# A change to a kernel

A Trainium2 kernel in raw Bass. Each change is traced through the code before it is run; then its result is given, and at the end why.

## The inputs

From the reference program:

~~~python
D_MODEL = 1024
BATCH = 1
SEQ = 256
DEPTH = 2
N_META = 16
BLK = 128
PAD = BLK - N_META
ROPE_THETA = 10000.0
EPS = 1e-6
NEG = -1e30
FOX_HEADS = 8
FOX_DH = 64
MLA_HEADS = 8
MLA_NOPE = 64
MLA_ROPE = 32
MLA_V = 64
MLA_QLORA = 384
MLA_KVLORA = 256
SWA_HEADS = 8
SWA_KV_HEADS = 2
SWA_DH = 64
WINDOW = 128
BRANCH_W = 512
N_BRANCH = 3
SPLIT_SIZES = (
    FOX_HEADS * FOX_DH, FOX_HEADS * FOX_DH, FOX_HEADS * FOX_DH, FOX_HEADS, BRANCH_W,
    MLA_QLORA, MLA_KVLORA, MLA_ROPE, BRANCH_W,
    SWA_HEADS * SWA_DH, SWA_KV_HEADS * SWA_DH, SWA_KV_HEADS * SWA_DH, BRANCH_W,
    N_BRANCH * D_MODEL,
)
N_IN = sum(SPLIT_SIZES)
MIX_W = D_MODEL // 4
N_BRANCH_2 = 4
CHUNK = 64
ROPE_BASE = 10000.0
CONV_K = 4
RET_HEADS = 4
RET_DK = MIX_W // RET_HEADS
RET_DV = MIX_W // RET_HEADS
SSD_HEADS = 4
SSD_P = MIX_W // SSD_HEADS
SSD_N = 128
SSD_GROUPS = 2
SSD_CONV_CH = MIX_W + 2 * SSD_GROUPS * SSD_N
GLA_HEADS = 4
GLA_DK = MIX_W // (2 * GLA_HEADS)
GLA_DV = MIX_W // GLA_HEADS
def setup_inputs(seed=0):
    out = dict(first_inputs(seed))
    for name, value in second_inputs(seed + 1).items():
        if name != "x":
            out[name + "_2"] = value
    return out
def setup_inputs(seed=0):
    import zlib
    import numpy as np
    out = dict(_drawn_inputs(seed))
    spreads = {}
    factors = {'norm_g': 3.106,
     'g_cq': 8.0,
     'g_ckv': 6.299,
     'sinks': 5.607,
     'ret_norm_g_2': 20.437,
     'ssd_conv_b_2': 3.099,
     'ssd_norm_g_2': 11.948,
     'gla_b_alpha_2': 3.5,
     'gla_norm_g_2': 21.0,
     'ml_conv_b_2': 7.532,
     'ml_b_i_2': 64.0,
     'ml_norm_g_2': 22.315,
     'final_norm_g_2': 7.742,
     'ffn_norm_g_2': 6.651}
    for name, (base, spread) in spreads.items():
        noise = np.random.default_rng([zlib.crc32(name.encode()), seed]).standard_normal(out[name].shape)
        drawn = base * np.exp(spread * noise) if base else spread * noise
        out[name] = jnp.asarray(drawn.astype(out[name].dtype))
    for name, factor in factors.items():
        out[name] = (out[name] * factor).astype(out[name].dtype)
    return out
~~~

## The kernel

This version passes the check below. Parts that the changes do not touch are left out, as marked.

~~~python
from contextlib import ExitStack
import numpy as np
import concourse.bass as bass
from concourse import mybir
F32 = mybir.dt.float32
F32R = mybir.dt.float32r
U32 = mybir.dt.uint32
ALU = mybir.AluOpType
ACT = mybir.ActivationFunctionType
AX = mybir.AxisListType
P = 128
D = 1024
KT = D // P
DEPTH = 2
META = 16
SEQ = 256
TA = META + SEQ
EPS = 1e-6
NEG = -1e30
THETA = 10000.0
SLOT = 2080
NSLOT = 4
# ... lines 23 to 28 stand in the diff
EXPERTS = 8
NF = FF // P
CAP = 104
PASSES = -(-SEQ // CAP)
W2B = 384
# ... lines 34 to 38 left out
def constants():
# ... lines 40 to 44 left out
        at = sum(x.shape[1] for x in parts)
# ... lines 46 to 58 left out
    put("ident", np.eye(P, dtype=f))
# ... lines 60 to 69 left out
    for name, window in (("causal", TA), ("band", P)):
        m = np.zeros((P, 0), f)
        for q0, nq in TT:
            rel = (q0 + i)[:, None] - np.arange(q0 + nq)[None, :]
# ... lines 74 to 91 left out
def build(nc, a, consts, out, events):
    ccols, _, c_shared, c_first = constants()
    with ExitStack() as ctx:
# ... lines 95 to 102 left out
        at_tail = -(-(at_ring + first_block + sum(n for _, n in ccols.values()) - c_first + 620) // 8) * 8
# ... lines 104 to 119 left out
        def carve(*shape):
            n = int(np.prod(shape))
            top[0] += n
            first = top[0] - n
            assert top[0] <= limit and (first >= n_low or top[0] <= n_low), (first, n, limit)
            if first < n_low:
                return shaped(mem_low[:, first:top[0]], shape)
            return shaped(mem_high[:, first - n_low:top[0] - n_low], shape)
# ... lines 128 to 136 left out
        def high_places(*shape):
            _, v = carve_both(*shape)
            return v.bitcast(F32), v
        wring, wring_r = zip(*[carve_both(SLOT) for _ in range(NSLOT)])
        hring, hring_r = zip(*[high_places(SLOT) for _ in range(NHIGH)])
# ... lines 142 to 154 left out
        tsc = carve(4, TA)
# ... lines 156 to 158 left out
        def const(name, parts=P):
            at, n = ccols[name]
            if at < c_shared:
                return cs[0:parts, at:at + n]
            if at < c_first:
                return cs1[0:parts, at - c_shared:at - c_shared + n]
            return cs2[0:parts, at - c_first:at - c_first + n]
# ... lines 166 to 172 left out
        vf, vm, vw = carve(3, 512), carve(3, 512), carve(3, P)
        cqkv = gates[:, 0:5, :]
        raw1 = gates_r[:, 16:24, :].bitcast(F32), gates_r[:, 16:24, :], zs_r[:, 0:8, :]
        low_rank = gates_r[:, 5:10, :].bitcast(F32), gates_r[:, 5:10, :], gates_r[:, 10:15, :]
        top[0] = at_sq
        sm = [carve(432) for _ in range(2)]
        ptm = [carve(W2B) for _ in range(2)]
        ptx = [carve(TA) for _ in range(2)]
        assert top[0] <= at_sq + KT * TA
        late = asc.rearrange("p a b -> p (a b)")
        ptm += [late[:, W2B * i:W2B * (i + 1)] for i in range(2)]
        ptx += [late[:, 2 * W2B:2 * W2B + TA], tsc[:, 0, :]]
        top[0] = mark
        T = SEQ
        c_all = sum(n for _, n in ccols.values())
        gates2, gates2_r = carve_both(32, T)
        raw2 = gates2_r[:, 16:24, :].bitcast(F32), gates2_r[:, 16:24, :], gates2_r[:, 24:32, :]
        turned = gates2[:, 0:2, :]
# ... lines 191 to 206 left out
        aw = [carve(W2B) for _ in range(2)]
        seg = [carve(W2B) for _ in range(2)]
        agla = carve(4, W2B)
# ... lines 210 to 215 left out
        lx = [carve(T) for _ in range(2)]
        lq = [carve(T) for _ in range(2)]
        lk = [carve(T) for _ in range(2)]
        o2 = sq[:, :, 0:T]
        ytok = sq.rearrange("p a b -> p (a b)")[:, 0:2 * D].rearrange("p (t d) -> p t d", t=2)
        x2, h2 = x[:, :, META:TA], h[:, :, 0:T]
# ... lines 222 to 235 left out
        raw, raw_r = map(list, zip(*[carve_both(2048) for _ in range(6)]))
        top[0] = mark
        hi_f, hi_r = zip(*[high_places(2048) for _ in range(HI)])
        for _ in range(1):
# ... lines 240 to 244 left out
        for _ in range(1):
# ... lines 246 to 249 left out
        he_f, he_h = zip(*[high_places(KT, CAP) for _ in range(2)])
        he_l = [high_places(KT, CAP)[1] for _ in range(2)]
# ... lines 252 to 255 left out
        pall_f, pall_r = zip(*[high_places(2, CAP) for _ in range(2)])
# ... lines 257 to 267 left out
        banks = [ctx.enter_context(nc.psum_tensor(f"bank{i}", [P, 512], F32)) for i in range(8)]
        ACC = banks[0:2]
        SB = banks[2:4]
        TB = banks[4:6]
        XB = banks[6]
        OB = banks[7]
# ... lines 274 to 280 left out
        def sig(name, *key, by=1):
            s = family(name)
            counts[name] += by
            new[(name, *key)] = counts[name]
            value_of[0] = s, counts[name]
            return s, by
        def at(name, *key):
            return family(name), events.get((name, *key), 1)
# ... lines 289 to 295 left out
        tiles = []
# ... lines 297 to 324 left out
        def pput(name, n):
            pcol[name] = sum(k for _, k in pcol.values()), n
# ... lines 327 to 391 left out
        rope_no = {name: i for i, (name, _) in enumerate(R)}
# ... lines 393 to 397 left out
        def scores2(pe, l, i):
# ... lines 399 to 409 left out
            if m:
                row = (rowa, None, rowm)[m - 1]
                for c, i0 in ((0, 0), (256, P)):
                    ins = pe.matmul(TB[g % 2][:, c:c + T - i0], const("sel", 4)[:, hd * P:(hd + 1) * P],
                                    row[0:4, i0:T], start=True, stop=True)
            ins.then_inc(*sig("s2_full", g))
        def pv2(pe, l, i):
# ... lines 417 to 426 left out
            for bank, lhs in ((OB, lambda t: vtok[:, m, t, 64 * hd:64 * hd + 64]), (XB, lambda t: const("ones")[:, 0:64])):
                if bank is OB or m == 3:
                    for t, c, i0 in ((0, 0, 0), (1, 256, P)):
                        ins = pe.matmul(bank[o0:o0 + 64, i0:T], lhs(t), w[:, c:c + T - i0],
                                        start=(t == 0), stop=(t == 1), skip_group_check=True)
            if hd % 2:
                if m == 3:
                    ins = pe.matmul(XB[:, 256:512], const("selpair", 4)[:, (hd // 2) * P:(hd // 2 + 1) * P],
                                    rowe[0:4, :], start=True, stop=True, skip_group_check=True)
                ins.then_inc(*sig("o2_full", g // 2))
        def levels2(pe, l, n):
# ... lines 438 to 442 left out
            for t in range(2 if n < 8 else 1):
                for hd in range(4):
                    k_, q_ = lk[n % 2][32 * hd:32 * hd + 32, :], lq[n % 2][32 * hd:32 * hd + 32, :]
                    q0 = t * P if n < 8 else P
                    ins = pe.matmul((*SB, *TB)[hd][:, t * P:(t + 1) * P], k_[:, t * P:(t + 1) * P], q_[:, q0:q0 + P],
                                    start=True, stop=True)
            ins.then_inc(*sig("level_full", l, n))
        YB = [*SB, *TB]
        UB = [(XB, OB), (ACC[0], ACC[1])]
        STEPS = [(2 * c, 2) for c in range(10)] + [(20, 1), (21, 1)]
        def up_parts(F, m):
            c, (f0, nf) = next((c, s_) for c, s_ in enumerate(STEPS) if s_[0] <= F < s_[0] + s_[1])
            raw = mring[c % 3][:, 2048 * m:2048 * m + KT * nf * P].rearrange("p (k c) -> p k c", k=KT)
            rest = (v[:, KT * P * m:KT * P * (m + 1)].rearrange("p (k c) -> p k c", k=KT)
                    for v in (*(r_[(splits_before_ffn[0] + F) % NHIGH] for r_ in (hring, hring_r)),
                              wring_r[(chunks_before_ffn[0] + F) % NSLOT]))
            return c, raw[:, :, (F - f0) * P:(F - f0 + 1) * P], *rest
        def mlp(pe, l, total):
# ... lines 461 to 471 left out
            for c, (f0, nf) in enumerate(STEPS):
                for f in range(nf):
                    F = f0 + f
# ... lines 475 to 489 left out
                    for m, k, i in order:
                        if F == 0 and (m, k, i) == (0, 0, 1):
                            total(TB[1], ("ffn", l), sq[:, 0, :], T)
                        _, _, _, high, low = up_parts(F, m)
# ... lines 494 to 501 left out
                            ins.then_inc(*sig(f"up{m}", F))
                if c:
                    down(c - 1)
# ... lines 505 to 524 stand in the diff
            kind, hd = g % 24 // 8, g % 8
            for i in (g, g + 1):
                pe.wait_ge(*at("pt_act", i))
                pe.wait_ge(*at("pt_dve", i))
# ... lines 529 to 538 stand in the diff
        def rope_tile(name):
            return 2 * (name[0] == "rk") + name[2]
        def first_row(l):
            return META if l == DEPTH - 1 else 0
# ... lines 543 to 561 left out
        def moe_pe(pe, gemm, open_group):
# ... lines 563 to 573 left out
            for t in range(2):
                ins = pe.matmul(XB[:, t:t + 1], sq[:, 0, t * P:(t + 1) * P], const("ones")[:, 0:1], start=True, stop=True)
            ins.then_inc(*sig("token_sums", 0))
            for t in range(2):
                for c in range(2):
                    for k in range(4):
                        ins = pe.transpose(YB[2 * t + c][:, k * P:(k + 1) * P], gained(4 * c + k)[:, t * P:(t + 1) * P],
                                           const("ident"))
# ... lines 582 to 585 left out
            gemm(("place", 1), [(const("ones"), sel0), (tri, sel1)], lambda b: b[:, 0:8])
            gemm(("total",), [(const("ones"), sel0), (const("ones"), sel1)], lambda b: b[:, 0:8])
            pe.wait_ge(*evacuated("total"))
            def gather(p, e):
                pe.wait_ge(family("m_pall"), p * EXPERTS + e + 1)
                for j in range(2):
                    for t in range(2):
                        for part in (htok_h, htok_l):
                            ins = pe.matmul((XB, OB)[j][0:CAP, :], pall_r[e % 2][:, t, :], part[:, t, 512 * j:512 * j + 512],
                                            start=(t == 0 and part is htok_h), stop=(t == 1 and part is htok_l))
                    ins.then_inc(family("m_picked"), 1)
            def spread(p, e):
                pe.wait_ge(family("m_picked_out"), p * 2 * EXPERTS + 2 * e + 2)
                for j in range(2):
                    for k in range(4):
                        ins = pe.transpose((XB, OB)[j][:, k * CAP:(k + 1) * CAP],
                                           picked[0:CAP, (4 * j + k) * P:(4 * j + k + 1) * P], const("ident", CAP)[:, 0:CAP])
                    if j:
                        for t in range(2):
                            ins = pe.matmul(OB[0:CAP, 4 * CAP:4 * CAP + 1], pall_f[e % 2][:, t, :],
                                            route[:, 5, 8 * t + e:8 * t + e + 1], start=(t == 0), stop=(t == 1))
                    ins.then_inc(family("m_gathered"), 1)
            def slot_turn(p, e):
                pe.wait_ge(family("m_he"), p * 2 * EXPERTS + min(2 * e + 4, 2 * EXPERTS))
                for t in range(2):
                    ins = pe.transpose(XB[0:CAP, t * P:(t + 1) * P], pall_f[e % 2][:, t, :], const("ident"))
                ins.then_inc(family("m_gt_full"), 1)
            def up(p, g):
# ... lines 614 to 618 left out
                for half in range(2):
                    n = up_tile(g, half)
                    pe.wait_ge(family("m_split"), p * TILES + n + 1)
                    for k in range(4):
                        kk = 4 * half + k
                        for i, (h_, w_) in enumerate(((he_h, hi_r[n % HI]), (he_h, raw_r[n % RAW]), (he_l, hi_r[n % HI]))):
# ... lines 625 to 627 left out
            def turn(p, g):
                pe.wait_ge(family("m_hidden"), p * UPS + g + 1)
                for f in range(2):
                    ins = pe.transpose(TB[g % 2][:, f * CAP:(f + 1) * CAP], act_e[0:CAP, g % 2, f * P:(f + 1) * P],
                                       const("ident", CAP)[:, 0:CAP])
                ins.then_inc(family("m_turned"), 1)
            def down(p, d):
# ... lines 635 to 640 left out
                for f in range(2):
                    for half in range(2):
                        at_ = f * D + 512 * half
                        for i, (a_, w_) in enumerate(((act_h, hi_r[n % HI]), (act_h, raw_r[n % RAW]), (act_l, hi_r[n % HI]))):
# ... lines 645 to 648 left out
            def scatter(p, e, r):
# ... lines 650 to 654 left out
                for j in range(2):
                    for part in (ye_h, ye_l):
                        ins = pe.matmul((XB, OB)[r % 2][:, j * T:(j + 1) * T], part[0:CAP, (2 * r + j) * P:(2 * r + j + 1) * P],
# ... lines 658 to 693 left out
        def moe_act(act):
            A, cp = nc.scalar.activation, nc.scalar.copy
            act.wait_ge(*at("token_sums", 0))
            A(token_root, XB[:, 0:2], ACT.Sqrt, bias=eps[:, 0:1], scale=1.0 / D).then_inc(*sig("token_root", 0))
# ... lines 698 to 705 left out
            def high(p, n):
                act.wait_ge(family(f"m_raw{n % RAW}"), p * (16 * TILES // RAW) + 16 * (n // RAW + 1))
                act.wait_ge(*tile_done(p, n - HI))
                cp(hi_r[n % HI], raw[n % RAW]).then_inc(family("m_high"), 1)
# ... lines 710 to 713 left out
            def picked_out(p, e):
                for j in range(2):
                    act.wait_ge(family("m_picked"), p * 2 * EXPERTS + 2 * e + j + 1)
                    cp(picked[0:CAP, 512 * j:512 * j + 512], (XB, OB)[j][0:CAP, :]).then_inc(family("m_picked_out"), 1)
# ... lines 718 to 722 left out
            def y_high(p, e):
                act.wait_ge(*tile_done(p, down_tile(HALF * e + HALF - 1)))
                for j in range(2):
                    cp(ye_h[0:CAP, 512 * j:512 * j + 512], SB[j][0:CAP, :]).then_inc(family("m_y_high"), 1)
            def body(p):
                for s in range(UPS + 2):
# ... lines 729 to 744 left out
                    if c == 0 and e:
                        act.wait_ge(family("m_gt_full"), p * EXPERTS + e)
                        cp(gt_r[0:CAP, :], XB[0:CAP, 0:T]).then_inc(family("m_gt"), 1)
# ... lines 748 to 751 left out
                    if s >= 2:
                        act.wait_ge(family("m_turned"), p * UPS + s - 1)
                        cp(act_h[:, s % 2, :], TB[s % 2][:, 0:2 * CAP]).then_inc(family("m_act_high"), 1)
# ... lines 755 to 758 left out
        def moe_dve(dve, st):
# ... lines 760 to 840 left out
            def add(p, e, r):
                dve.wait_ge(family("m_scattered"), p * 4 * EXPERTS + 4 * e + r + 1)
                v = x2[:, 2 * r:2 * r + 2, :]
                TTn(v, (XB, OB)[r % 2][:, :].rearrange("p (j c) -> p j c", j=2), v, ALU.add).then_inc(family("m_added"), 1)
            def body(p):
                place(p, 0)
                for s in range(UPS + 2):
# ... lines 848 to 867 left out
                    if s >= 2:
                        dve.wait_ge(family("m_act_high"), p * UPS + s - 1)
                        TTn(act_l[:, s % 2, :], TB[s % 2][:, 0:2 * CAP], act_f[:, s % 2, :], ALU.subtract)\
# ... lines 871 to 890 left out
        def _(pe):
# ... lines 892 to 897 left out
            def gemm(name, mms, out, chunk=None):
                bank = open_group(name)
                for i, (lhsT, rhs) in enumerate(mms):
                    ins = pe.matmul(out(bank), lhsT, rhs, start=(i == 0), stop=(i == len(mms) - 1))
# ... lines 902 to 904 left out
            def chunk(pieces):
# ... lines 906 to 908 left out
                return n, [wring[n % NSLOT][:, o:o + k * c].rearrange("p (k c) -> p k c", k=k) for o, k, c, _ in pieces]
# ... lines 910 to 912 left out
            def split_pieces(src, kt, c, cuts):
                n, first = len(chunks), len(tiles)
                chunks.append([(0, kt, c, src.rearrange("(k p) c -> p k c", p=P))])
                splits.append((n, kt, c, first))
                tiles.extend((len(splits) - 1, c0, c1) for c0, c1 in zip(cuts, cuts[1:]))
                high, low = hring_r[(len(splits) - 1) % NHIGH], wring_r[n % NSLOT]
                return n, first, *(v[:, 0:kt * c].rearrange("p (k c) -> p k c", k=kt) for v in (high, low))
            seen = [-1]
            def gemm3(name, ch, c0, m, operands, out, slots=tuple(range(KT)), key=None, src=(hh, hl)):
# ... lines 922 to 926 left out
                bank = open_group(name)
                kinds = ((high, src[0], "h_high"), (high, src[1], "h_ready"), (low, src[0], None))
                kt = range(len(slots))
                order = [(k, i) for k in kt for i in range(3)]
                if key is not None:
                    order = [(k, i) for k in kt for i in (0, 2)] + [(k, 1) for k in kt]
                for k, i in order:
# ... lines 934 to 937 left out
                    ins = pe.matmul(out(bank), lhsT, rhs, start=((k, i) == order[0]), stop=((k, i) == order[-1]))
# ... lines 939 to 945 left out
            def gemm3_two(names, ch, cols, m, lo, n, key, src=(hh, hl), between=None):
# ... lines 947 to 953 left out
                for part in ((0, 1), (2,)):
                    if part == (2,) and between:
                        between()
                    for name, bank, c0 in zip(names, two, cols):
                        for k in range(KT):
                            for i in part:
# ... lines 960 to 962 left out
                                ins = pe.matmul(bank[0:m, lo:n], w_[:, k, c0:c0 + m], h_[:, k, lo:n],
# ... lines 964 to 973 left out
            def total(bank, key, acc, n):
                pe.wait_ge(*at("squares_added", key, bank is OB))
                pe.matmul(bank[:, 0:n], const("ones"), acc[:, 0:n], start=True, stop=True)\
                    .then_inc(*sig("sum_full", bank is OB, key))
            def feat3(name, ch, c0, m, n, lo=0, **kw):
                gemm3(name, ch, c0, m, lambda w_, h_: (w_, h_[:, lo:n]), lambda b: b[0:m, lo:n], **kw)
            def tok3(name, ch, c0, m, t0, nt, **kw):
                gemm3(name, ch, c0, m, lambda w_, h_: (h_[:, t0:t0 + nt], w_), lambda b: b[0:nt, 0:m], **kw)
# ... lines 982 to 984 left out
            for j in range(KT):
                bank = open_group(("xt", j))
                for t, (t0, nt) in enumerate(TT):
                    ins = pe.transpose(bank[:, t0:t0 + nt], xs[0:nt, t * D + j * P:t * D + (j + 1) * P],
                                       const("ident", nt)[:, 0:nt])
                ins.then_inc(*sig(f"acc_full{j % 2}", "xt", j))
            def rope2(name):
                pe.wait_ge(*evacuated(*name))
                gemm(("rot", *name), [(const("rot64"), asc[:, rope_tile(name), 0:T])], lambda b: b[:, 0:T])
            for l in range(DEPTH):
                win, m0 = a["w_in"], first_row(l)
                ch = split_chunk(win, l, 2056, 2312)
                gemm3_two((("cq", l, 0), ("cq", l, 1)), ch, (0, P), P, m0, TA, ("raw", l), raw1[1:],
                          (lambda: total(XB, ("raw", l), sq[:, 0, :], TA)) if l else None)
                ch = split_chunk(win, l, 2312, 2568)
                feat3(("cq", l, 2), ch, 0, P, TA, lo=m0, src=raw1[1:])
                if l == 0:
                    pe.wait_ge(*at("tables_rest"))
                    total(XB, ("raw", l), sq[:, 0, :], TA)
# ... lines 1004 to 1007 left out
                for nm, lo in (("fq", 0), ("fk", 512)):
# ... lines 1009 to 1013 left out
                    if nm == "fq":
                        ch = split_chunk(win, l, 1536, 1672)
                        feat3(("ff", l), ch, 0, 8, TA)
# ... lines 1017 to 1023 stand in the diff
                    feat3(("z", l, 1 + j), ch, j * P, P, TA, lo=m0)
                ch = split_chunk(win, l, 1928, 2056)
                feat3(("z", l, 3), ch, 0, P, TA, lo=m0)
                for j in range(4):
# ... lines 1028 to 1030 left out
                    if j == 1:
# ... lines 1032 to 1034 left out
                        gemm(("krr", l), [(const("rot32", 32)[:, 0:32], asc[0:32, 3, :])], lambda b: b[0:32, 0:TA])
                        pe.wait_ge(*evacuated("cq", l, 4))
                        least = [eps[:, i:i + 1].broadcast_to((P, P)) for i in (2, 3)]
                        gemm(("sscq", l), [(const("ones"), qw[:, k, m0:]) for k in range(3)] + [(least[0], sq[:, 0, m0:])],
                             lambda b: b[:, m0:TA])
                        gemm(("ssckv", l), [(const("ones"), qw[:, k, :]) for k in (3, 4)] + [(least[1], sq[:, 0, :])],
                             lambda b: b[:, 0:TA])
                def rope_group(name, m, mat, lo=m0):
                    pe.wait_ge(*evacuated(*name))
                    gemm(("rot", *name), [(const(mat, m), asc[0:m, rope_no[name] % 2, lo:])], lambda b: b[0:m, lo:TA])
# ... lines 1045 to 1047 left out
                    feat3(("wq", l, j), ch, j % 2 * P, P, TA, lo=m0)
                    if j:
                        rope_group(("wq", l, j - 1), P, "rot64")
# ... lines 1051 to 1057 stand in the diff
                    if j % 2 == 0:
                        ch = split_chunk(win, l, 4008 + j * P, 4008 + (j + 2) * P)
                    feat3(("z", l, 8 + j), ch, j % 2 * P, P, TA, lo=m0)
# ... lines 1061 to 1067 left out
                    if j < 2:
                        rope_group(("mr", l, j), P, "rot32")
                ch = split_pieces(a["w_ukv"][l], 2, 1024, (0, 256, 512, 1024))
# ... lines 1071 to 1077 stand in the diff
                pe.wait_ge(*at("rope_done", len(ropes(l)) * (l + 1) - 1))
                pe.wait_ge(*at("kr_spread", l))
                pe.wait_ge(*at("c_moved", l))
                for i in range(24):
# ... lines 1082 to 1088 left out
                    for t0, nt in TT[m0 > 0:]:
                        ins = pe.matmul(SB[g % 2][0:nt, c:c + t0 + nt], q[0:K, hd, t0:t0 + nt],
                                        kk[0:K, kh, 0:t0 + nt], start=True, stop=True)
                        c += t0 + nt
# ... lines 1093 to 1121 left out
            for l in range(DEPTH):
                def totals():
                    total(XB, ("mix", l), tsc[:, 0, :] if l == 0 else sq[:, 0, :], T)
                    if l == 0:
                        total(OB, ("mix", l), sq[:, 0, :], T)
# ... lines 1127 to 1172 left out
                def gate_units(n):
                    for _ in range(n):
# ... lines 1175 to 1182 left out
                bank = open_group(("rt", l))
                for t in range(2):
                    ins = pe.transpose(bank[:, 68 * t:68 * t + 68], rows[0:68, t * P:(t + 1) * P], const("ident", 68)[:, 0:68])
                ins.then_inc(*sig(f"acc_full{unit['rt', l] % 2}", "rt", l))
                pe.wait_ge(*at("conv_ready", l, 1))
                for t in range(2):
                    bank = open_group(("sxt", l, t))
                    for j in range(2):
                        ins = pe.transpose(bank[:, j * P:(j + 1) * P], conv[:, j, t * P:(t + 1) * P], const("ident"))
# ... lines 1192 to 1210 left out
                for k, (mat, feature_tiles) in enumerate(NORMS):
                    gemm(("ssm", l, k), [(const(mat), squ[:, t, :]) for t in feature_tiles], lambda b: b[:, 0:T])
# ... lines 1213 to 1247 left out
        def _(sp):
# ... lines 1249 to 1267 left out
            sp.dma_start(xs[0:META, 0:D], a["meta_tokens"]).then_inc(*sig("x_loaded", 0, by=16))
# ... lines 1269 to 1304 left out
        def _(pool):
# ... lines 1306 to 1324 left out
            pool.wait_ge(*at("pt_act", 24 * DEPTH - 1))
# ... lines 1326 to 1340 left out
        def _(act):
            A, cp = nc.scalar.activation, nc.scalar.copy
            st = Steps(act, "act_own")
            for i, (dst, src) in enumerate(param_dmas[:n1]):
                act.dma_start(dst, src, allow_slow_non_contiguous=True).then_inc(*sig("params" if i else "norm_gains", i, by=16))
            act.dma_start(cs1, consts[:, c_shared:c_first]).then_inc(*sig("tables1", by=16))
            high_no = [0]
            def freed_by(i):
                s_, _, _ = tiles[i]
                if s_ < NHIGH:
                    return -1
                (_, *form, first), (_, *form_old, old), after = splits[s_], splits[s_ - NHIGH], splits[s_ - NHIGH + 1][3]
                return min(old + i - first, after - 1) if form_old == form else after - 1
            def high_parts(until, done=None):
                while high_no[0] < until and (done is None or freed_by(high_no[0]) <= done):
# ... lines 1356 to 1358 left out
                    n, kt, c, first = splits[s_]
# ... lines 1360 to 1363 left out
                    raw, high = (v[:, 0:kt * c].rearrange("p (k c) -> p k c", k=kt)[:, :, c0:c1]
                                 for v in (wring[n % NSLOT], hring_r[s_ % NHIGH]))
                    cp(high, raw).then_inc(*sig("w_high", i))
# ... lines 1367 to 1376 left out
            def high_tile(key, k, src, slot, n, lo=0):
                st.settle()
                cp(hh[:, slot, lo:n], src[:, lo:n]).then_inc(*sig("h_high", key, k))
# ... lines 1380 to 1386 left out
            def root_of_sum(bank, key, slot, n, least=0):
                act.wait_ge(*at("sum_full", bank is OB, key))
                st(A(rstd[:, slot, 0:n], bank[:, 0:n], ACT.Sqrt, bias=eps[:, least:least + 1], scale=1.0 / D),
# ... lines 1390 to 1393 left out
            for l in range(DEPTH):
# ... lines 1395 to 1408 left out
                def high_some(tiles):
                    for k in tiles:
                        act.wait_ge(*at("h_raw", l, k))
                        cp(hh[:, k, :], h[:, k, :]).then_inc(*sig("h_high", l, k))
                if l:
                    root_of_sum(XB, ("raw", l), 0, TA)
                for j in range(5):
                    b = full(act, "cq", l, j)
                    lo = m0 if j < 3 else 0
                    st(cp(cqkv[:, j, lo:], b[:, lo:TA]))
                    st(A(qw[:, j, lo:], b[:, lo:TA], ACT.Square), free("cq", l, j))
                    ahead("cq", l, j)
                    if l == 0 and j == 2:
                        root_of_sum(XB, ("raw", l), 0, TA)
# ... lines 1423 to 1429 left out
                for nm, dst, lo in (("fq", qf, m0), ("fk", kf, 0)):
                    for j in range(4):
                        b = full(act, nm, l, j)
                        st(cp(dst[0:64, 2 * j, lo:], b[0:64, lo:TA]))
                        st(cp(dst[0:64, 2 * j + 1, lo:], b[64:128, lo:TA]), free(nm, l, j))
# ... lines 1435 to 1438 left out
                    if nm == "fq":
                        act.wait_ge(*evacuated("ff", l))
                        st(A(asc[0:8, 0, :], tsc[0:8, 3, :], ACT.Abs))
                        z_tile(0)
# ... lines 1443 to 1449 stand in the diff
                for j in range(1, 4):
                    z_tile(j)
                z_tile(4)
# ... lines 1453 to 1457 left out
                for i in range(5):
                    name = "low_rank", l, i // 3 * 3
                    act.wait_ge(*at("h_raw", name, i % 3))
                    st(cp(low_rank[1][:, i, :], cqkv[:, i, :]), sig("h_high", name, i % 3))
                def rope_raw(name, m, lo=m0):
# ... lines 1463 to 1468 left out
                    st.settle()
                    st(cp(asc[0:m, r % 2, lo:], b[0:m, lo:TA]), free(*name))
                    ahead(*name)
# ... lines 1472 to 1478 stand in the diff
                for j in range(8, 12):
                    z_tile(j)
                for j in range(2):
                    rope_raw(("mr", l, j), P)
                for nm, dst, lo in (("mq", qm, m0), ("mk", km, 0)):
                    for j in range(4):
                        b = full(act, nm, l, j)
# ... lines 1486 to 1498 stand in the diff
                    sc = (64 ** -0.5, 96 ** -0.5, 64 ** -0.5)[kind]
                    s_ = stat[:, g % 2, :]
                    act.wait_ge(*at("neg_max", g))
# ... lines 1502 to 1504 left out
                    for t, (t0, nt) in list(enumerate(TT))[m0 > 0:]:
                        n = t0 + nt
                        st(A(sm[g % 2][0:nt, c:c + n], sm[g % 2][0:nt, c:c + n], ACT.Exp, scale=sc,
                             bias=s_[0:nt, 3 + t:4 + t], accum_out=s_[0:nt, 6 + t:7 + t]),
# ... lines 1509 to 1515 left out
                def high_branch(n):
                    act.wait_ge(*at("y_ready", 12 * l + 4 * n + 3))
                    for k, slot in enumerate(branch_slots(n)):
# ... lines 1519 to 1550 left out
            def copy_unit(dst, name, part, scale=1.0):
                b = full(act, *name)
                st(A(dst, b[part, 0:dst.shape[-1]], ACT.Copy, scale=scale), free(*name))
                ahead(*name)
            for l in range(DEPTH):
# ... lines 1556 to 1558 left out
                if l == 0:
                    root_of_sum(XB, ("mix", l), 0, T, 1)
                    root_of_sum(OB, ("mix", l), 1, T)
                def high_some(tiles):
                    for k in tiles:
                        act.wait_ge(*at("h_raw", ("mix", l), k))
                        cp(hh[:, k, 0:T], h[:, k, 0:T]).then_inc(*sig("h_high", ("mix", l), k))
                for j, name in enumerate((nm, l, i) for nm in ("rq", "rk") for i in range(2)):
                    copy_unit(asc[:, rope_tile(name), 0:T], name, slice(0, P))
                    if j == 2:
                        if l:
                            root_of_sum(XB, ("mix", l), 0, T)
# ... lines 1571 to 1597 left out
                def gate_tanh(n):
                    for _ in range(n):
# ... lines 1600 to 1606 left out
                for src, dst, n in ((tsc[0:36, 0, 0:T], 0, 36), (lg, 1, P)):
                    st(A(asc[0:n, dst, 0:T], src, ACT.Abs))
                    st.settle()
                    st(A(asc[0:n, dst, 0:T], asc[0:n, dst, 0:T], ACT.Exp, scale=-1.0))
                st(A(stat[0:4, 1, 15:16], pc(f"a_log{l}", parts=4), ACT.Exp))
                st.settle()
                for dst, n in ((0, 36), (1, P)):
                    st(A(asc[0:n, dst, 0:T], asc[0:n, dst, 0:T], ACT.Ln, bias=1.0), sig("ln2", l, dst))
# ... lines 1615 to 1646 left out
                def up_high(F, m):
# ... lines 1648 to 1654 left out
                    c, raw, _, high, _ = up_parts(F, m)
                    act.wait_ge(*at(f"mlp_w13_{c % 3}", c))
                    st(cp(high, raw), sig("up_high", F, m))
# ... lines 1658 to 1684 left out
                if l == 0:
                    up_high(1, 0)
                    up_high(1, 1)
                    root_of_sum(TB[1], ("ffn", l), 0, T)
                    st.settle()
                    st(cp(hh[:, :, 0:T], raw3[0]), sig("raw_moved", 0))
                    act.wait_ge(*at("h_ready", ("ffn", l), KT - 1))
                    st(cp(hl[:, :, 0:T], raw3_lf), sig("raw_moved", 1))
# ... lines 1693 to 1706 left out
            st(A(token_root, XB[:, 0:2], ACT.Sqrt, bias=eps[:, 0:1], scale=1.0 / D), sig("token_root", 1))
# ... lines 1708 to 1710 left out
                st(A(ytok[:, 0, 512 * c:512 * c + 512], YB[c][:, :], ACT.Identity, scale=token_scale[:, 0:1]),
                   sig("act_scaled", c))
        @block.vector
# ... lines 1714 to 1719 stand in the diff
                dve.wait_ge(*at("h_high", key, k))
                st(V.scalar_tensor_tensor(out=raw[2][:, k, 0:n], in0=src[:, k, 0:n], scalar=pc(gain, k),
                                          in1=raw[0][:, k, 0:n], op0=ALU.mult, op1=ALU.subtract), sig("h_ready", key, k))
# ... lines 1723 to 1745 left out
            def normalise(root, slot, gcol, src, dst, tiles, done, n=TA, d0=0, lo=0, then=None):
# ... lines 1747 to 1750 left out
                for i, k in enumerate(tiles):
                    st(V.scalar_tensor_tensor(out=dst[:, k, lo:n - d0], in0=src[:, k, d0 + lo:n], scalar=pc(gcol, i),
# ... lines 1753 to 1764 left out
            def low_until(until):
                while low_no[0] < until:
# ... lines 1767 to 1769 left out
                    n, kt, c, _ = splits[s_]
                    dve.wait_ge(*at("w_high", i))
                    raw, high, low = (v[:, 0:kt * c].rearrange("p (k c) -> p k c", k=kt)[:, :, c0:c1]
# ... lines 1773 to 1779 left out
            def low_up(F, m):
                dve.wait_ge(*at("up_high", F, m))
                _, raw, high, _, low = up_parts(F, m)
# ... lines 1783 to 1793 left out
            for l in range(DEPTH):
# ... lines 1795 to 1833 left out
                st(V.tensor_tensor_scan(tsc[0:8, 2, :], const("ones", 8)[:, 0:1].broadcast_to((8, TA)),
# ... lines 1835 to 1843 left out
                def rope(name, m, cos, sin, mat_src, outs, done, c0=m0):
# ... lines 1845 to 1849 left out
                    for i, (dst, lo, hi) in enumerate(outs):
                        st(V.tensor_tensor(dst[:, c0:], tsc[lo:hi, 0, c0:], tsc[lo:hi, 1, c0:], ALU.add),
# ... lines 1852 to 1854 left out
                rope(("krr", l), 32, const("cos32", 32), const("sin32", 32), asc[0:32, 3, :],
# ... lines 1856 to 1867 left out
                for j in range(4):
                    r = rope_no["wq", l, j]
                    low_after("wq", l, j)
                    rope(("rot", "wq", l, j), P, const("cos64"), const("sin64"), asc[:, r % 2, :],
# ... lines 1872 to 1875 left out
                rope(("rot", "wk", l), P, const("cos64"), const("sin64"), asc[:, r % 2, :],
# ... lines 1877 to 1881 left out
                for j in range(4):
                    low_after("mq", l, j)
                    if j < 2:
                        r = rope_no["mr", l, j]
                        rope(("rot", "mr", l, j), P, const("cos32"), const("sin32"), asc[:, r % 2, :],
                             [(qm[64:96, 4 * j + i, :], 32 * i, 32 * i + 32) for i in range(4)],
                             lambda: sig("rope_done", r))
                for j in range(4):
                    low_after("mk", l, j)
# ... lines 1891 to 1897 stand in the diff
                    st(V.scalar_tensor_tensor(out=zs[:, j, m0:], in0=OB[:, m0:TA], scalar=0.5, in1=zs[:, j, m0:],
                                              op0=ALU.mult, op1=ALU.mult), sig("y_ready", pair))
                for i in range(24):
# ... lines 1901 to 1904 left out
                    mask = const("band" if kind == 2 else "causal")
# ... lines 1906 to 1911 left out
                    for t, (t0, nt) in list(enumerate(TT))[m0 > 0:]:
                        n = t0 + nt
                        st(V.tensor_tensor_reduce(out=sm[g % 2][0:nt, c:c + n], in0=SB[g % 2][0:nt, c:c + n],
                                                  in1=mask[0:nt, c:c + n], scale=1.0, scalar=-3e38, op0=ALU.add,
                                                  op1=ALU.max, accum_out=s_[0:nt, t:t + 1]),
# ... lines 1917 to 1934 left out
                    for t, (t0, nt) in list(enumerate(TT))[m0 > 0:]:
                        n = t0 + nt
                        st(V.tensor_scalar(sm[g % 2][0:nt, c:c + n], sm[g % 2][0:nt, c:c + n],
                                           s_[0:nt, 9 + t:10 + t], None, ALU.mult),
# ... lines 1939 to 1943 left out
                def low_branch(n):
                    for k, slot in enumerate(branch_slots(n)):
# ... lines 1946 to 1952 left out
                for n in range(3):
                    for j in range(KT):
# ... lines 1955 to 1958 left out
                        dst = sq[:, j, m0:] if n == 0 else tsc[:, j % 4, m0:]
                        st(V.scalar_tensor_tensor(out=dst, in0=gates[:, n * 8 + j, m0:], scalar=1.0, in1=b[:, m0:TA],
                                                  op0=ALU.add, op1=ALU.mult), free("br", l, n, j))
                        if n:
                            st.settle()
                            st(V.tensor_tensor(sq[:, j, m0:], sq[:, j, m0:], dst, ALU.add),
# ... lines 1965 to 2005 left out
            def rope2(name, dst):
# ... lines 2007 to 2011 left out
                st(TTn(dst, tsc[:, 2, 0:T], tsc[:, 3, 0:T], ALU.add), sig("rope_done", rope_no[name]))
# ... lines 2013 to 2029 left out
            def scan(dst, src, op, n0, n1_):
                st(V.tensor_tensor_scan(dst, const("ones")[n0:n1_, 0:1].broadcast_to((n1_ - n0, T)), src, 0.0,
                                        ALU.mult, op))
            def pair_done(l, pair):
                m, p = ORDER2[pair // 2], pair % 2
                dve.wait_ge(*at("o2_full", 8 * l + pair))
                dst = o2[:, 2 * m + p, :]
                done = lambda: sig("o2_read", 8 * l + pair)
                if m in (0, 2):
                    st(V.tensor_copy(dst, OB[:, 0:T]), done())
                elif m == 1:
                    st(S3(out=tsc[:, 2, 0:T], in0=conv[:, p, :], scalar=pc(f"d{l}", p), in1=OB[:, 0:T], op0=ALU.mult,
                          op1=ALU.add))
                    st.settle()
                    st(S3(out=dst, in0=tsc[:, 2, 0:T], scalar=0.5, in1=zs2[:, 2 + p, :], op0=ALU.mult, op1=ALU.mult),
                       done())
                else:
                    st(TS(tsc[:, 2, 0:T], XB[:, 0:T], -1.0, None, ALU.mult))
                    st.settle()
                    st(TTn(tsc[:, 2, 0:T], tsc[:, 2, 0:T], XB[:, 0:T], ALU.max))
                    st.settle()
                    st(TTn(tsc[:, 2, 0:T], tsc[:, 2, 0:T], XB[:, 256:512], ALU.max))
# ... lines 2052 to 2055 left out
            for l in range(DEPTH):
# ... lines 2057 to 2233 left out
                for m, (nm, k0) in enumerate((("ret", 0), ("ssd", 2), ("gla", 3), ("ml", 5))):
                    for p in range(2):
                        j = 2 * m + p
                        k = 2 if m == 1 else k0 + p
                        dst = zs2[:, j, :] if m == 1 else tsc[:, j % 4, 0:T]
# ... lines 2239 to 2251 left out
                for n in range(4):
                    for j in range(KT):
# ... lines 2254 to 2257 left out
                        dst = sq[:, j, 0:T] if n == 0 else tsc[:, j % 4, 0:T]
# ... lines 2259 to 2345 left out
    for _ in range(2):
# ... lines 2347 to 2353 left out
~~~

## The check

Each version is built for the chip and then run in the instruction-level simulator with its race detector on. The run must end, and the outputs must be finite and agree with the reference within bounds. A version can fail by a data race, a semaphore race, a deadlock, NaN or inf, wrong values, a read of memory that it has not written, or a refusal by the build. The simulator fills memory that was never written with NaN and refuses most reads of bytes that still belong to an earlier tile. The race detector takes semaphore waits and drains, with what follows from them, as order. Queue order serves between TensorE's matmuls and transposes, except in the row-tile case below; on another engine it does not order a compute instruction's write after an earlier compute instruction's read, whatever the distance. It also counts as data races, when nothing orders them, two engines on one PSUM bank and 32-partition quadrant, reads included; two matmuls from different row tiles of one tiling mode into one bank and quadrant; and two Pool instructions in which different Q7 cores both read or both write the same 16 partitions, the cores being counted from each operand's start partition. A wait on an engine's compute instruction covers its earlier compute instructions. Most reads of SBUF or PSUM bytes last written under another tensor's name are refused, padding included.

## Change 1, to the kernel above

~~~diff
--- before.py
+++ after.py
@@ -23,6 +23,8 @@
 NHIGH = 2
 AHEAD = NHIGH * 2
 TT = [(0, META), (META, P), (META + P, P)]
+KEYS = [(0, P), (P, P), (2 * P, META)]
+PT_B, PT_C, PT_END = TA, TA + 160, TA + 192
 HEADS = 8
 LV = [64, 32, 16, 8, 4, 2, 1]
 FF = 2816
@@ -505,20 +507,22 @@
             down(11)
         def transposes(pe, g):
             pe.wait_ge(*at("p_ready", g))
-            if g >= 1:
-                pe.wait_ge(*at("pt_dve", g - 1))
             if g >= 2:
+                pe.wait_ge(*at("pt_dve", g - 2))
                 pe.wait_ge(*at("pt_act", g - 2))
             c = first_row(g // 24)
-            p = sm[g % 2]
-            for qt, (q0, nq) in enumerate(TT):
+            p, bank = sm[g % 2], TB[g % 2]
+            for q0, nq in TT:
                 if not q0 and c:
                     continue
-                for kt in range(qt + 1):
-                    k0, nk = TT[kt]
-                    dst = (XB[0:nk, q0:q0 + nq], TB[g % 2][0:nk, q0 - META:q0 - META + nq],
-                           TB[g % 2][0:nk, 256:384])[kt]
-                    ins = pe.transpose(dst, p[0:nq, c + k0:c + k0 + nk], const("ident", nq)[:, 0:nq])
+                ins = pe.transpose(bank[0:min(P, q0 + nq), q0:q0 + nq], p[0:nq, c:c + min(P, q0 + nq)],
+                                   const("ident", nq)[:, 0:nq])
+                if q0 == META:
+                    ins = pe.transpose(bank[0:META, PT_B:PT_B + 32], p[96:P, c + P:c + P + META],
+                                       const("ident")[96:P, 96:P])
+                if q0 > META:
+                    ins = pe.transpose(bank[:, PT_B + 32:PT_C], p[:, c + P:c + 2 * P], const("ident"))
+                    ins = pe.transpose(bank[0:META, PT_C:PT_END], p[96:P, c + 2 * P:c + TA], const("ident")[96:P, 96:P])
                 c += q0 + nq
             ins.then_inc(*sig("pt_full", g))
         def pv_pair(pe, g):
@@ -529,10 +533,10 @@
             if g >= 2:
                 pe.wait_ge(*at("y_ready", g // 2 - 1))
             lo = first_row(g // 24)
-            for t, nk, q0 in ((0, META, lo), (1, P, META), (2, P, META + P)):
+            for t, nk, q0 in ((0, P, lo), (1, P, P - META), (2, META, 2 * P - META)):
                 for i in range(2):
                     v, v0 = ((vf, 64 * (hd + i)), (vm, 64 * (hd + i)), (vw, 64 * (hd // 4)))[kind]
-                    rhs = (ptx[(g + i) % 4][0:META, lo:], ptm[(g + i) % 4][:, 0:256], ptm[(g + i) % 4][:, 256:384])[t]
+                    rhs = (ptx[(g + i) % 4][:, lo:], ptm[(g + i) % 4][:, 0:160], ptm[(g + i) % 4][0:META, 160:192])[t]
                     ins = pe.matmul(OB[64 * i:64 * i + 64, q0:TA], v[0:nk, t, v0:v0 + 64], rhs,
                                     start=(t == 0), stop=(t == 2), skip_group_check=True)
             ins.then_inc(*sig("o_full", g // 2))
@@ -1017,7 +1021,7 @@
                         feat3(("z", l, 0), ch, 8, P, TA, lo=m0)
                 for c in range(2):
                     ch = split_chunk(win, l, 1024 + 256 * c, 1280 + 256 * c)
-                    for t, (t0, nt) in enumerate(TT):
+                    for t, (t0, nt) in enumerate(KEYS):
                         tok3(("fv", l, t, c), ch, 0, 256, t0, nt)
                 ch = split_chunk(win, l, 1672, 1928)
                 for j in range(2):
@@ -1051,7 +1055,7 @@
                 ch = split_chunk(win, l, 3752, 4008)
                 feat3(("wk", l), ch, 0, P, TA)
                 rope_group(("wq", l, 3), P, "rot64")
-                for t, (t0, nt) in enumerate(TT):
+                for t, (t0, nt) in enumerate(KEYS):
                     tok3(("wv", l, t), ch, P, P, t0, nt)
                 rope_group(("wk", l), P, "rot64", 0)
                 for j in range(4):
@@ -1071,7 +1075,7 @@
                 for j in range(4):
                     feat3(("mk", l, j), ch, j * P, P, TA, slots=(3, 4), key=None if j else ("low_rank", l, 3),
                           src=low_rank[1:])
-                for t, (t0, nt) in enumerate(TT):
+                for t, (t0, nt) in enumerate(KEYS):
                     gemm3(("mv", l, t), ch, 512, 512, lambda w_, h_: (h_[:, t0:t0 + nt], w_), lambda b: b[0:nt, 0:512],
                           slots=(3, 4), src=low_rank[1:])
                 pe.wait_ge(*evacuated("mv", l, 2))
@@ -1443,7 +1447,7 @@
                         st.settle()
                         st(A(asc[0:8, 1, :], asc[0:8, 0, :], ACT.Exp, scale=-1.0))
                 for c in range(2):
-                    for t, (t0, nt) in enumerate(TT):
+                    for t, (t0, nt) in enumerate(KEYS):
                         b = full(act, "fv", l, t, c)
                         st(cp(vf[0:nt, t, 256 * c:256 * c + 256], b[0:nt, 0:256]), free("fv", l, t, c))
                     ahead("fv", l, 2, c)
@@ -1472,7 +1476,7 @@
                 for j in range(4):
                     rope_raw(("wq", l, j), P)
                 rope_raw(("wk", l), P, 0)
-                for t, (t0, nt) in enumerate(TT):
+                for t, (t0, nt) in enumerate(KEYS):
                     b = full(act, "wv", l, t)
                     st(cp(vw[0:nt, t, :], b[0:nt, 0:P]), free("wv", l, t))
                 ahead("wv", l, 2)
@@ -1486,13 +1490,13 @@
                         st(cp(dst[0:64, 2 * j, lo:], b[0:64, lo:TA]))
                         st(cp(dst[0:64, 2 * j + 1, lo:], b[64:128, lo:TA]), free(nm, l, j))
                         ahead(nm, l, j)
-                for t, (t0, nt) in enumerate(TT):
+                for t, (t0, nt) in enumerate(KEYS):
                     b = full(act, "mv", l, t)
                     st(cp(vm[0:nt, t, :], b[0:nt, 0:512]), free("mv", l, t))
                 ahead("mv", l, 2)
                 def pt_copy(g):
                     act.wait_ge(*at("pt_full", g))
-                    st(cp(ptm[g % 4][:, :], TB[g % 2][:, 0:W2B]), sig("pt_act", g))
+                    st(cp(ptx[g % 4][:, m0:], TB[g % 2][:, m0:TA]), sig("pt_act", g))
                 for i in range(24):
                     g = 24 * l + i
                     kind, hd = i // 8, i % 8
@@ -1714,6 +1718,8 @@
         def _(dve):
             V = nc.vector
             st = Steps(dve, "dve_own")
+            for b in TB:
+                st(V.memset(b[:, 0:PT_END], 0.0))
             dve.wait_ge(*at("memory_set"))
             fg, fw = (par1[:, pcol1[name][0]:pcol1[name][0] + 8] for name in ("final_g", "final_w"))
             def raw_low(key, raw, gain, src, k, n):
@@ -1891,7 +1897,7 @@
                 low_after("mv", l, 2)
                 def pt_copy(g):
                     dve.wait_ge(*at("pt_full", g))
-                    st(V.tensor_copy(ptx[g % 4][0:META, m0:], XB[0:META, m0:TA]), sig("pt_dve", g))
+                    st(V.tensor_copy(ptm[g % 4][:, 0:192], TB[g % 2][:, PT_B:PT_END]), sig("pt_dve", g))
                 def gated(pair):
                     dve.wait_ge(*at("o_full", pair))
                     j = pair % 12
~~~

### Trace

1. Hunks in order, changes only.
- Constants: `KEYS = (0,128),(128,128),(256,16)`; `PT_B=272, PT_C=432, PT_END=464`.
- `transposes`: wait `pt_dve g-1` becomes `pt_dve g-2`; every destination is now in `TB[g % 2]`; XB is dropped; three 32-row pieces start at partition 96.
- `pv_pair`: key tiles 128/128/16; rhs is `ptx[:, lo:]`, `ptm[:, 0:160]`, `ptm[0:16, 160:192]`.
- PE `fv`, `wv`, `mv` and the matching ACT copies: `TT` becomes `KEYS`.
- ACT `pt_copy`: writes `ptx[g % 4][:, m0:]` from `TB[g % 2][:, m0:TA]`, increments `pt_act`.
- DVE start: memset of `TB` columns 0:464.
- DVE `pt_copy`: writes `ptm[g % 4][:, 0:192]` from `TB[g % 2][:, 272:464]` in place of reading XB; increments `pt_dve`.

2. Geometry of the transposes, layer 0, c=0.
- Query tile 0 writes bank[0:16, 0:16] from p[0:16, 0:16]. c becomes 16.
- Query tile 16 writes bank[0:128, 16:144] from p[:, 16:144], keys 0..127. The next piece writes bank[0:16, 272:304] from p[96:128, 144:160], which is queries 112..143 against keys 128..143. c becomes 160.
- Query tile 144 writes bank[:, 144:272] (keys 0..127), bank[:, 304:432] from p[:, 288:416] (keys 128..255), and bank[0:16, 432:464] from p[96:128, 416:432] (keys 256..271, queries 240..271).
- The last source column is 432, the width of `sm`. Column 464 is byte 1856, inside the 2048-byte bank.
- In layer 1 c starts at 16 and tile 0 is skipped, so the same source columns are read.

3. Are causal entries lost? In query tile 16, rows 0..95 are queries 16..111, and they never see key 128 or above. In tile 144, rows 0..95 are queries 144..239, below key 256. The dropped blocks are masked zeros under the causal mask and under the band alike. Nothing is lost.

4. Does `pv_pair` line up?
- t=1: q0=128-16=112, output 112:272 is 160 columns, and `ptm[:, 0:160]` holds bank 272:432, that is queries 112..143 then 144..271.
- t=2: q0=240, 32 columns, and `ptm[0:16, 160:192]` holds queries 240..271.
- t=0: `ptx[:, lo:]` covers lo..271.
- The V tiles are filled by `KEYS`: 128, 128 and 16 rows on the PE and ACT sides alike, and `v[0:nk, t, ...]` reads 128, 128, 16. The widths and key numbers agree.

5. Unwritten bytes: ACT reads all partitions of columns 0:16, where the transposes write only partitions 0..15, and DVE reads all partitions of 272:304 and 432:464. The added memset of 0:464 on both TB banks covers these, and it precedes `p_ready` on the DVE stream, on which `transposes` waits. A DVE write to PSUM in fp32 is allowed. The zeros also matter as values: keys 16..127 for queries 0..15, and keys 144..255 for queries 112..143. They survive as long as nothing else writes those cells of TB before layer 0 attention. Named units signal through `acc_full`, which points to ACC, but the bank choice in `gemm3_two` and `open_group` is left out and stays undecided.

6. Do the row tiles conflict? In layer 0 the 16-row transpose at row 0 and the 32-row transpose at row 96 both write quadrant 0 of the same bank. Between them stands the 128-row transpose of query tile 16, which uses all rows. The Trainium skill's PSUM page says row tiles of one tiling mode into one bank and quadrant can collide; it does not say whether an intervening full-array matmul separates them. This stays a secondary risk. In layer 1 the first of the pair is absent.

7. Reuse of TB by PE: at g the PE waits on `pt_dve g-2` and `pt_act g-2`, both readers of the same bank two heads earlier. Dropping `pt_dve g-1` is harmless because XB is no longer a target. For g=2 both readers of TB[0] at g=0 have finished. PE against the readers is ordered.

8. Reader against reader. Before the change, ACT read `TB[g % 2][:, 0:W2B]` and DVE read `XB[0:META, m0:TA]`, two different banks. Now take g=0:
- ACT: `act.wait_ge(*at("pt_full", g))`, then a copy from `TB[0][:, 0:272]`, partitions 0..127.
- DVE: `dve.wait_ge(*at("pt_full", g))`, then a copy from `TB[0][:, 272:464]`, partitions 0..127.

Both wait on the same increment, set by the last transpose of head g. Neither waits for the other's `pt_act` or `pt_dve`. The columns are disjoint, but the bank and all four quadrants are the same. The Trainium skill's PSUM page says ScalarE and VectorE reads of one bank and quadrant together raise a collision, disjoint columns included, and return wrong data. The check counts it as well.

9. Could the surrounding loop order the two? The call places of `pt_copy` are left out. The visible exchange is DVE `neg_max(g)`, ACT exp of g, DVE scaling to `p_ready(g)`, PE transposes. For the copies of head g, an ordering would need a later ACT step awaited by DVE before its own copy, or the reverse. A middle head could obtain that by chance from the exp of g+1, depending on the call places. The last head of a layer, i=23, has no later head whose exp or maximum could carry an order. Its two copies follow `pt_full` alone, and `pv_pair` needs both: it waits on `pt_act` and `pt_dve` for g and g+1, so `o_full` cannot separate them either. The printed lines give no order.

10. New writers of the SBUF targets. ACT now writes `tsc[:, 0, :]` (ptx slot 3), which DVE used for the ropes. Those DVE steps precede `p_ready`, the transposes and `pt_full`, so ACT is behind them. DVE now writes `ptm[2]` and `ptm[3]` in `asc`, earlier written by ACT and read by PE. DVE waits on `pt_full`, which follows PE's rope gemms, and the ACT writes precede the exp that leads to `p_ready`. Slot reuse at g+4: the wait on `pt_full` printed beside the copies comes after PE's earlier reads of ptm and ptx, and both engines also handle `o_full` or its successors. No fault is shown there.

11. Operands: ACT and DVE read PSUM fp32 and write SBUF; transposes start at partition 96 with a matching `ident[96:P, 96:P]`. No refusal by the build follows from the printed lines.

12. Weighing: values and widths agree, and the waits close in the right direction, so neither a deadlock nor a refusal is expected. The fault met first should be the unordered ACT and DVE reads of one TB bank across the same quadrants, at the earliest heads or at the latest at the last head of a layer. The row-tile pair in step 6 would be reported under the same class. The forecast is a data race by PSUM bank conflict.

Verdict before the run: it fails with a data race (chance of passing: 7 in 100).

### Result

The version failed with a data race.

~~~text
PsumBankConflict: PSUM bank conflict (core 0): PE WRITE(bank4) and the earlier PE WRITE(bank4) both use PSUM bank 4, partitions 0-31, and nothing orders them: the earlier instruction is PE instruction #1151 and engine PE is only synchronized with PE instructions through #1123. PSUM collision: two Tensor Engine matmuls from different row tiles (stationary operands at SBUF partitions 0 and 96, tiling mode 32x128) write the same PSUM bank quadrant (partitions 0-15 and 0-15) without ordering. The PE array runs different row tiles of one tiling mode concurrently; on trn2 this is NRT error 1004 (PSUM_COLLISION) at 4 or more fp32 columns per matmul and silently wrong sums at 1-2 columns.
Prior Instruction I-1375 :  PE Matmult wait:S[p_ready]>=1 out=[dt.float32@bank4_set:[[512, 16], [1, 16]]] in=[dt.float32@mem_high_set+4900:[[36367, 16], [1, 16]], dt.float32@mem_high_set+2176:[[36367, 16], [1, 16]]] start_tensor_calc=True stop_tensor_calc=True is_transpose=True tile_size=(32, 32) tile_position=(0, 0) 
Current Instruction I-1377 :  PE Matmult out=[dt.float32@bank4_set+272:[[512, 16], [1, 32]]] in=[dt.float32@mem_high_set+3496228:[[36367, 32], [1, 32]], dt.float32@mem_high_set+3493552:[[36367, 32], [1, 16]]] start_tensor_calc=True stop_tensor_calc=True is_transpose=True tile_size=(32, 32) tile_position=(96, 0) 
~~~

## Trying a fix

Step 6 found the pair: I-1375 (PE #1151, row 0) and I-1377 (row 96), both in bank4, synchronized only through #1123. Sending `PT_B:PT_END` to `XB` separates these row tiles and step 8's two readers; with that single bank the patch also puts the wait on `pt_dve` of `g - 1` back.

~~~diff
--- before.py
+++ after.py
@@ -508,6 +508,7 @@
         def transposes(pe, g):
             pe.wait_ge(*at("p_ready", g))
+            if g >= 1:
+                pe.wait_ge(*at("pt_dve", g - 1))
             if g >= 2:
-                pe.wait_ge(*at("pt_dve", g - 2))
                 pe.wait_ge(*at("pt_act", g - 2))
             c = first_row(g // 24)
@@ -519,9 +520,9 @@
                                    const("ident", nq)[:, 0:nq])
                 if q0 == META:
-                    ins = pe.transpose(bank[0:META, PT_B:PT_B + 32], p[96:P, c + P:c + P + META],
+                    ins = pe.transpose(XB[0:META, PT_B:PT_B + 32], p[96:P, c + P:c + P + META],
                                        const("ident")[96:P, 96:P])
                 if q0 > META:
-                    ins = pe.transpose(bank[:, PT_B + 32:PT_C], p[:, c + P:c + 2 * P], const("ident"))
-                    ins = pe.transpose(bank[0:META, PT_C:PT_END], p[96:P, c + 2 * P:c + TA], const("ident")[96:P, 96:P])
+                    ins = pe.transpose(XB[:, PT_B + 32:PT_C], p[:, c + P:c + 2 * P], const("ident"))
+                    ins = pe.transpose(XB[0:META, PT_C:PT_END], p[96:P, c + 2 * P:c + TA], const("ident")[96:P, 96:P])
                 c += q0 + nq
             ins.then_inc(*sig("pt_full", g))
@@ -1719,5 +1720,5 @@
             V = nc.vector
             st = Steps(dve, "dve_own")
-            for b in TB:
+            for b in (*TB, XB):
                 st(V.memset(b[:, 0:PT_END], 0.0))
             dve.wait_ge(*at("memory_set"))
@@ -1898,5 +1899,5 @@
                 def pt_copy(g):
                     dve.wait_ge(*at("pt_full", g))
-                    st(V.tensor_copy(ptm[g % 4][:, 0:192], TB[g % 2][:, PT_B:PT_END]), sig("pt_dve", g))
+                    st(V.tensor_copy(ptm[g % 4][:, 0:192], XB[:, PT_B:PT_END]), sig("pt_dve", g))
                 def gated(pair):
                     dve.wait_ge(*at("o_full", pair))
~~~

`TB` keeps row tile 0 and full-array transposes and only ACT reads it; `XB` receives row tile 96 and full-array ones and only DVE reads it. The restored wait was in the passing kernel, so a deadlock is unlikely. The printed totals before attention write `XB` only below column 272, so the zeros should survive. A left-out writer of those columns, or the swapped ownership of `ptm` and `ptx`, remains the risk; a pass is more likely than not. Chance of passing: 77 in 100.

The patched version passed the check.

The pass confirms the split over `TB` and `XB` in the simulator; the patched version was not run on a chip. It cures the fault. The key tiles stay; given up are the release of `XB` and the looser wait on `pt_dve` of `g - 2`. No run tested the reader separation or the `XB` memset alone.

## Why change 1 failed

The deciding rule comes from the check's text: two row tiles of one tiling mode may not write one bank and quadrant unordered, and queue order between them does not serve. The message, read with the code, shows that the full-array transpose of query tile 16 between the pair does not count as order for the checker. Before the change every transpose here had its operands starting at row 0, so no second row tile came up.

A chip is unclear: the outputs are wide enough for the error that the message gives, but whether a full-array matmul in between already keeps them apart is open.

The trace in hindsight. The outcome was reached with the wrong cause in front. Step 6 found the reported pair but kept it as "a secondary risk". Step 12 is false in "The fault met first should be the unordered ACT and DVE reads": the message reports two PE writes. Step 1 is false in "three 32-row pieces start at partition 96": there are two, at `PT_B` and `PT_C`; the piece at `PT_B + 32` reads `p[:, ...]`.

The result settles step 6's doubt for the checker. Steps 8 and 9 rest on left-out call places of `pt_copy`. That pair of readers is likely a second fault, which the run did not report; the patched version lacks it, since its DVE copy reads `XB` and no longer `TB[g % 2]`. Its pass shows no harm from step 5's doubt about the zeros, but their `PT_B` part now lies in `XB`, so for those cells of `TB` the doubt stays open. Step 5 is too narrow in "before layer 0 attention": layer 1 uses the `PT_B` zeros too, so a write between the layers would matter as well.

To carry over. When a change lets matmuls or transposes from different row tiles of one tiling mode write one PSUM bank and quadrant, look for an order between them by semaphore waits or drains, or give each row tile its own bank. For the checker a full-array matmul in between is no such order.
